# A change to a kernel

A Trainium2 kernel in raw Bass. Each change is traced through the code before it is run; then its result is given, and at the end why.

## The inputs

From the reference program:

~~~python
D_MODEL = 1024
BATCH = 1
SEQ = 256
DEPTH = 2
GRID_W = 64
Q_BLOCK = 128
HEAD_DIM = 64
N_BRANCH = 4
BRANCH_W = 256
MLA_HEADS = 4
MLA_NOPE = 64
MLA_ROPE = 32
MLA_V = 64
MLA_Q_LORA = 192
MLA_KV_LORA = 128
DIL_GROUPS = ((128, 1), (512, 4), (2048, 16))
DIL_N_GROUPS = 3
DIL_HEADS = 4
GQA_Q_HEADS = 4
GQA_KV_HEADS = 2
DIFF_HEADS = 4
DIFF_D = 32
DIFF_V = 64
D_FF = 3584
N_EXPERTS = 8
TOP_K = 2
D_EXPERT = 3584
ROPE_THETA = 10000.0
LN_EPS = 1e-5
RMS_EPS = 1e-6
DIFF_NORM_EPS = 1e-5
DEEPNORM_ALPHA = (2 * DEPTH) ** 0.25
DEEPNORM_BETA = (8 * DEPTH) ** -0.25
IN_SPLITS = (
    MLA_Q_LORA,
    MLA_KV_LORA,
    MLA_ROPE,
    3 * DIL_N_GROUPS * DIL_HEADS * HEAD_DIM,
    GQA_Q_HEADS * HEAD_DIM,
    2 * GQA_KV_HEADS * HEAD_DIM,
    2 * DIFF_HEADS * 2 * DIFF_D,
    DIFF_HEADS * DIFF_V,
    N_BRANCH * D_MODEL,
)
N_IN = sum(IN_SPLITS)
kernel_name = 'hybrid_gated_mixer_encoder'
_drawn_inputs = setup_inputs
def setup_inputs(seed: int = 0) -> dict:
    key = jax.random.key(seed)
    ks = iter(jax.random.split(key, 32))
    L = DEPTH
    n_even = (DEPTH + 1) // 2
    n_odd = DEPTH // 2
    def nrm(shape, scale):
        return jax.random.normal(next(ks), shape, jnp.float32) * scale
    def gain(shape):
        return 1.0 + nrm(shape, 0.02)
    return {
        'x': nrm((BATCH, SEQ, D_MODEL), 1.0),
        'ln_emb_g': gain((D_MODEL,)),
        'ln_emb_b': nrm((D_MODEL,), 0.02),
        'w_in': nrm((L, D_MODEL, N_IN), D_MODEL ** -0.5),
        'b_gate': nrm((L, N_BRANCH, D_MODEL), 0.02),
        'mla_q_norm': gain((L, MLA_Q_LORA)),
        'mla_kv_norm': gain((L, MLA_KV_LORA)),
        'mla_w_uq': nrm((L, MLA_Q_LORA, MLA_HEADS * (MLA_NOPE + MLA_ROPE)), MLA_Q_LORA ** -0.5),
        'mla_w_ukv': nrm((L, MLA_KV_LORA, MLA_HEADS * (MLA_NOPE + MLA_V)), MLA_KV_LORA ** -0.5),
        'gqa_q_norm': gain((L, HEAD_DIM)),
        'gqa_k_norm': gain((L, HEAD_DIM)),
        'diff_lambda': nrm((L, 4, DIFF_D), 0.1),
        'diff_subln': gain((L, DIFF_V)),
        'w_branch': nrm((L, N_BRANCH, BRANCH_W, D_MODEL), BRANCH_W ** -0.5),
        'w_out': nrm((L, D_MODEL, D_MODEL), D_MODEL ** -0.5 * DEEPNORM_BETA),
        'ln1_g': gain((L, D_MODEL)),
        'ln1_b': nrm((L, D_MODEL), 0.02),
        'ffn_w13': nrm((n_even, D_MODEL, 2 * D_FF), D_MODEL ** -0.5),
        'ffn_w2': nrm((n_even, D_FF, D_MODEL), D_FF ** -0.5 * DEEPNORM_BETA),
        'moe_router': nrm((n_odd, D_MODEL, N_EXPERTS), D_MODEL ** -0.5),
        'moe_w13': nrm((n_odd, N_EXPERTS, D_MODEL, 2 * D_EXPERT), D_MODEL ** -0.5),
        'moe_w2': nrm((n_odd, N_EXPERTS, D_EXPERT, D_MODEL), D_EXPERT ** -0.5 * DEEPNORM_BETA),
        'ln2_g': gain((L, D_MODEL)),
        'ln2_b': nrm((L, D_MODEL), 0.02),
    }
def setup_inputs(seed=0):
    import zlib
    import numpy as np
    out = dict(_drawn_inputs(seed))
    spreads = {}
    factors = {'b_gate': 8.0,
     'mla_q_norm': 8.0,
     'mla_kv_norm': 8.0,
     'gqa_q_norm': 8.0,
     'gqa_k_norm': 8.0,
     'diff_subln': 8.0}
    for name, (base, spread) in spreads.items():
        noise = np.random.default_rng([zlib.crc32(name.encode()), seed]).standard_normal(out[name].shape)
        drawn = base * np.exp(spread * noise) if base else spread * noise
        out[name] = jnp.asarray(drawn.astype(out[name].dtype))
    for name, factor in factors.items():
        out[name] = (out[name] * factor).astype(out[name].dtype)
    return out
~~~

## The kernel

This version passes the check below. Parts that the changes do not touch are left out, as marked.

~~~python
import math
from contextlib import ExitStack
import numpy as np
import concourse.bass as bass
from concourse import mybir
F32 = mybir.dt.float32
F32R = mybir.dt.float32r
I32 = mybir.dt.int32
ALU = mybir.AluOpType
ACT = mybir.ActivationFunctionType
AX = mybir.AxisListType
P = 128
D = 1024
S = 256
NT = S // P
DK = D // P
DEPTH = 2
GRID_W = 64
FF = 3584
NE = 8
TOP_K = 2
MAX_ITEMS = NE + 1
NBR = 4
# ... lines 24 to 27 left out
ALPHA = (2 * DEPTH) ** 0.25
LN_EPS, RMS_EPS, DIFF_EPS = 1e-5, 1e-6, 1e-5
FAR = 1e30
HALF = P // 2
# ... lines 32 to 45 left out
SLOTS = [(C_DQK, 512, True), (C_DIFFV, 256, False)] + \
# ... lines 47 to 58 left out
    m, j, half = ORDER[i]
# ... lines 60 to 69 left out
N_PROJ = 2 * len(SLOTS)
N_GATE = 5 * NBR
N_OUT = 4
N_MIX = N_PROJ + N_GATE + N_OUT
MIX_WIDTH = [4 * SLOTS[i // 2][1] for i in range(N_PROJ)] + [CH] * (N_GATE + N_OUT)
assert NX % RAW == 0 and N_MIX % RAW == 0 and NX % SPL == 0 and N_MIX % SPL == 0
def mix_base(l):
    return l * (N_MIX + NX)
DENSE_BASE = N_MIX
MOE_BASE = mix_base(1) + N_MIX
# ... lines 80 to 84 left out
def width_at(i):
    for l in range(DEPTH):
        if mix_base(l) <= i < mix_base(l) + N_MIX:
            return MIX_WIDTH[i - mix_base(l)]
    return CH
BRANCHES = (3, 1, 0, 2)
DIFF, DIL, LATE = range(3)
PARTS = [[("diff", h, t, m) for h in range(4) for t in range(NT) for m in range(2)],
# ... lines 93 to 96 left out
def unit_base(l, part):
    return l * N_UNIT + sum(len(PARTS[q]) for q in range(part))
N_PREP = 6
def side_plan():
    plan = {}
    def put(at, pieces):
        for piece in pieces:
            while at >= 2 * N_PROJ and (at - 2 * N_PROJ) % 10 == 9:
                at += 1
            plan.setdefault(divmod(at, 2), []).append(piece)
            at += 1
        return at
    late = [("unit", LATE, i) for i in range(len(PARTS[LATE]) + 3)]
    dil = [("unit", DIL, i) for i in range(len(PARTS[DIL]) + 3)]
# ... lines 111 to 121 stand in the diff
    at = put(at, [("turn", 3)])
    assert at <= 2 * (N_PROJ + N_GATE) - 2
    return plan
# ... lines 125 to 127 left out
for _l in range(DEPTH):
    for _u in PARTS[DIFF] + PARTS[DIL] + PARTS[LATE]:
# ... lines 130 to 174 left out
def encoder(nc, a):
    with ExitStack() as ctx:
        def sb(name, shape, dt=F32):
            return ctx.enter_context(nc.sbuf_tensor(name, shape, dt))
        def sem(name):
            return ctx.enter_context(nc.semaphore(name))
# ... lines 181 to 189 left out
        small = sb("small", [P, 2048])
        lamp = sb("lamp", [P, 4, 32])
        stat = sb("stat", [P, 96])
# ... lines 193 to 196 left out
        work = sb("work", [P, 13760])
        ps = ctx.enter_context(nc.psum_tensor("banks", [P, 8, 512], F32))
# ... lines 199 to 230 left out
        acc = y
# ... lines 232 to 256 left out
        tiles_of = table(3, NE)
# ... lines 258 to 260 left out
        w_uq0, w_uq1 = small[:, 0:384], small[0:64, 384:768]
        w_ukv = small[:, 768:1280]
        g_q, g_kv = small[:, 1280:1472], small[:, 1472:1600]
        g_gqa, g_sub = small[:, 1600:1984], small[:, 1984:2048]
        chunk_loaded = [sem(f"chunk_loaded{i}") for i in range(RAW)]
# ... lines 266 to 272 stand in the diff
        dve_step = sem("dve_step")
        turned4, turn_hi = sem("turned4"), sem("turn_hi")
        proj_used = [sem("proj_used_act"), sem("proj_used_dve")]
        var_ready, std_ready = sem("var_ready"), sem("std_ready")
        lam_sum, lam_exp = sem("lam_sum"), sem("lam_exp")
        scores, negmax, exps = sem("scores"), sem("negmax"), sem("exps")
        prob_turned, pv_done, out_taken = sem("prob_turned"), sem("pv_done"), sem("out_taken")
        branch_turned, branch_hi, branch_lo = sem("branch_turned"), sem("branch_hi"), sem("branch_lo")
        diff_normed = sem("diff_normed")
        turned_taken = [sem("turned_taken_act"), sem("turned_taken_dve")]
        prep_dve, prep_act, prep_pe = sem("prep_dve"), sem("prep_act"), sem("prep_pe")
        gate_biased, gate_open, branch_used = sem("gate_biased"), sem("gate_open"), sem("branch_used")
        branch_made = sem("branch_made")
        turn_lo, tile_made = sem("turn_lo"), sem("tile_made")
        silu_done, hid_made, hid_turned = sem("silu_done"), sem("hid_made"), sem("hid_turned")
        hidT_hi_done, hidT_lo_done = sem("hidT_hi_done"), sem("hidT_lo_done")
        x_hi_done, x_lo_done = sem("x_hi_done"), sem("x_lo_done")
        y_free, acc_added = sem("y_free"), sem("acc_added")
        picked, gathered, pick_turned, pickT_ready = sem("picked"), sem("gathered"), sem("pick_turned"), sem("pickT_ready")
        scattered = sem("scattered")
        pick_doubled, a_summed = sem("pick_doubled"), sem("a_summed")
        halves_step = sem("halves_step")
        gathered2, x2_hi_done, x2_lo_done = sem("gathered2"), sem("x2_hi_done"), sem("x2_lo_done")
        ln_tile = sem("ln_tile")
        router_hi, router_lo, logits_done = sem("router_hi"), sem("router_lo"), sem("logits_done")
        logits_copied, logits_turned = sem("logits_copied"), sem("logits_turned")
        expo_in, expo_out, sel_done, counted, items_known = sem("expo_in"), sem("expo_out"), sem("sel_done"), sem("counted"), sem("items_known")
        block = ctx.enter_context(nc.Block())
        def bank(i):
            return ps[:, i, :]
        def token_dst(c0, n, t):
            if c0 == 0:
                return cqkv[:, t, :]
            if c0 < C_DV + 768:
# ... lines 307 to 315 stand in the diff
            def __call__(self, ins):
                self.n += 1
                ins.then_inc(self.s, 1)
                self.eng.wait_ge(self.s, self.base + self.n)
        class Phases:
            def __init__(self, eng):
                self.eng, self.n = eng, 0
            def __call__(self):
                self.n += 1
                self.eng.drain().then_inc(phase_done, 1)
                self.eng.wait_ge(phase_done, 3 * self.n)
        @block.sync
# ... lines 328 to 334 stand in the diff
            def load(pos, i, src, width, k):
                static = isinstance(pos, int)
                s = slot_at(pos + i) if static else i % RAW
                if not static:
                    sp.wait_ge(lo_done, pos + (i - RAW + 1))
                elif pos + i >= RAW_MIX:
                    last = [q for q in range(pos + i) if slot_at(q) == s]
                    if last:
                        sp.wait_ge(lo_done, last[-1] + 1)
                    if DENSE_BASE <= pos + i < DENSE_BASE + RAW and s >= RAW_MIX:
                        sp.wait_ge(turned4, 4 * 2)
                dst = raw[:, s, 0:width].rearrange("p (k n) -> p k n", k=k)
                sp.dma_start(dst, src).then_inc(chunk_loaded[s], 16)
            def mixer(l):
                base = mix_base(l)
# ... lines 350 to 353 left out
                for c0, n, _feat in SLOTS:
                    for half in range(2):
                        load(base, i, w_in[:, 4 * half:4 * half + 4, c0:c0 + n], 4 * n, 4)
# ... lines 357 to 359 left out
                for n in BRANCHES:
                    for c in range(2):
                        for half in range(2):
                            c0 = C_GATE + n * D + c * 512
                            load(base, i, w_in[:, 4 * half:4 * half + 4, c0:c0 + 512], CH, 4)
                            i += 1
                    load(base, i, w_br[n], CH, 2)
                    i += 1
                for q in range(N_OUT):
                    load(base, i, w_out[:, 2 * q:2 * q + 2, :], CH, 2)
                    i += 1
            def load_params(l):
                if l == 0:
                    rest = slice(K_ID + P, K_ALL)
                    sp.dma_start(const[:, rest], a["consts"][:, rest]).then_inc(const_loaded, 16)
                sp.wait_ge(ln_tile, NT * (2 * l + 1))
                q = a["mla_w_uq"][l]
                for dst, src in ((lamp[:, :, :], a["diff_lambda"][l].partition_broadcast(P)),
# ... lines 378 to 381 left out
                    sp.dma_start(dst, src).then_inc(params_loaded, 16)
                for hd in range(6):
                    g = a["gqa_q_norm" if hd < 4 else "gqa_k_norm"][l].partition_broadcast(P)
                    sp.dma_start(g_gqa[:, hd * HD:(hd + 1) * HD], g).then_inc(params_loaded, 16)
                if l:
                    sp.wait_ge(lo_done, mix_base(l))
                sp.dma_start(gate_bias, a["b_gate"][l][BRANCHES[0]].partition_broadcast(P)).then_inc(bias_loaded, 16)
# ... lines 389 to 400 left out
            sp.wait_ge(turned4, 4 * 5)
            sp.dma_start(r_raw, a["moe_router"][0].rearrange("(k p) e -> p k e", p=P)).then_inc(router_loaded, 16)
            sp.dma_start(route_k, a["router_consts"]).then_inc(router_loaded, 16)
# ... lines 404 to 406 left out
            sp.wait_ge(items_known, 1)
# ... lines 408 to 413 left out
            for t in range(NT):
                sp.wait_ge(ln_tile, NT * 2 * DEPTH + t + 1)
                sp.dma_start(out[t], h[:, t, :]).then_inc(stored, 16)
            sp.wait_ge(stored, 16 * NT)
        @block.tensor
        def _(pe):
            phase = Phases(pe)
# ... lines 421 to 430 left out
            def turn(src, after):
                for b in range(4):
                    t, half = b // 2, b % 2
                    pe.wait_ge(ln_tile, NT * after + t + 1)
                    for i in range(4):
                        c = (4 * half + i) * P
                        mm = pe.transpose(bank(b)[:, i * P:(i + 1) * P], src[:, t, c:c + P], ident)
# ... lines 438 to 447 left out
            def side(l, i, half):
                for piece in SIDE.get((i, half), []):
                    if piece[0] == "unit":
                        unit(l, piece[1], piece[2])
                    elif piece[0] == "prep":
                        prepare(l, piece[1])
                    elif piece[0] == "turn":
                        turn_branch(l, piece[1])
            def project(l):
                base = mix_base(l)
                for s, (c0, n, feat) in enumerate(SLOTS):
                    b0 = 2 * (s % 2)
                    if s >= 2:
# ... lines 461 to 466 stand in the diff
                                k, first, last = 4 * half + kk, half == 0 and kk == 0, half == 1 and kk == 3
                                if feat:
# ... lines 469 to 478 left out
                                side(l, 2 * s + half, 0)
                        mm.then_inc(chunk_used, 1)
# ... lines 481 to 490 stand in the diff
                for k in range(2):
                    for t in range(NT):
# ... lines 493 to 514 left out
            def unit(l, part, i):
                us, base = PARTS[part], unit_base(l, part)
                turned = i - 2 if 2 <= i < len(us) + 2 else None
                if turned is not None:
                    u, kind = base + turned, us[turned][0]
# ... lines 520 to 523 left out
                    if turns_before(l, part, i):
                        pe.wait_ge(branch_lo, turns_before(l, part, i))
                    if kind == "dil" and i >= 4:
                        pe.wait_ge(out_taken, base + i - 3)
# ... lines 528 to 531 left out
                if i < len(us):
                    u, kind = base + i, us[i][0]
                    if i == 0:
# ... lines 535 to 537 left out
                        else:
                            for e in range(2):
                                pe.wait_ge(proj_used[e], l * len(SLOTS) + (SLOTS_DIFF if part == DIFF else SLOTS_DIL))
# ... lines 541 to 563 left out
            def prepare(l, stage):
                if stage == 1:
                    pe.wait_ge(prep_dve, 5 * l + 1)
                    pe.wait_ge(exps, unit_base(l, LATE))
# ... lines 568 to 571 left out
                if stage == 2:
                    pe.wait_ge(params_loaded, 16 * N_PARAM * (l + 1))
                    pe.wait_ge(branch_lo, 4 * l + 2)
# ... lines 575 to 602 left out
            def gates(l):
                base = mix_base(l)
                for q, n in enumerate(BRANCHES):
# ... lines 606 to 625 left out
                    pe.wait_ge(branch_lo, 4 * l + q + 1)
# ... lines 627 to 640 left out
            def output(l):
                base = mix_base(l)
                for q in range(N_OUT):
                    if q % 2 == 0:
                        pe.wait_ge(turn_lo, 4 * (3 * l + 1) + q + 2)
# ... lines 646 to 671 left out
            def expert(pos, g, tiles, item=None, packed=False):
# ... lines 673 to 680 left out
                for i, (m, j, half) in enumerate(ORDER):
# ... lines 682 to 717 left out
                    else:
                        if half == 0:
                            pe.wait_ge(hidT_lo_done, g * NB + (j + 1))
                        for t in range(tiles):
                            for kk in range(2):
                                for c in range(2):
                                    w = slice(kk * D + c * 512, kk * D + (c + 1) * 512)
# ... lines 725 to 746 left out
            def route():
# ... lines 748 to 762 left out
                pe.matmul(bank(3)[:, 0:NE], ones, sel[:, 0, :], start=True, stop=False)
                pe.matmul(bank(3)[:, 0:NE], tri, sel[:, 1, :], start=False, stop=True)
                pe.matmul(bank(4)[:, 0:NE], ones, sel[:, 0, :], start=True, stop=False)
# ... lines 766 to 778 stand in the diff
            mixer(1)
            route()
            phase()
# ... lines 782 to 785 left out
            with pe.Fori(0, items) as item:
# ... lines 787 to 789 left out
                    expert(pos, g, 1, item)
                with pe.Else():
                    with pe.If(kind == 1):
# ... lines 793 to 799 stand in the diff
            def split(pos, i, width=CH):
                q = i % SPL
                if isinstance(pos, int):
# ... lines 803 to 817 left out
            def load_gains(g, b):
                act.dma_start(small[:, 0:D], g.partition_broadcast(P)).then_inc(gains_loaded, 16)
                act.dma_start(small[:, D:2 * D], b.partition_broadcast(P)).then_inc(gains_loaded, 16)
            def norm_std(n):
                act.activation(stat[:, 94:95], ident[:, 0:1], ACT.Sqrt)
                act.wait_ge(var_ready, n + 1)
                act.activation(stat[:, 16:32], stat[:, 0:16], ACT.Sqrt).then_inc(std_ready, 1)
            def ahead(i):
                split(0, i + AHEAD, width_at(i + AHEAD))
            def side(l, i, half):
                for piece in SIDE.get((i, half), []):
                    if piece[0] == "unit":
                        unit(l, piece[1], piece[2])
                    elif piece[0] == "prep":
                        prepare(l, piece[1])
                    elif piece[0] == "turn":
# ... lines 834 to 837 left out
                    elif piece[0] == "diff_var":
                        norm_std(VAR_PREP[l])
                    elif piece[0] == "prep_var":
                        norm_std(VAR_PREP[l] + 1)
                    elif piece[0] == "lambda":
                        act.wait_ge(lam_sum, l + 1)
                        act.activation(stat[:, 50:52], stat[:, 48:50], ACT.Exp).then_inc(lam_exp, 1)
            def project(l):
                base = mix_base(l)
                for s, (c0, n, feat) in enumerate(SLOTS):
                    for half in range(2):
                        ahead(base + 2 * s + half)
                        side(l, 2 * s + half, 0)
                        if half:
                            b0 = 2 * (s % 2)
                            act.wait_ge(chunk_used, base + 2 * s + 2)
# ... lines 854 to 861 left out
            def unit(l, part, i):
                us, base = PARTS[part], unit_base(l, part)
                if i < len(us):
# ... lines 865 to 869 left out
                    src = bank(4 + i % 2)[:, 0:n] if part == LATE else prob[:, i % 3, 0:n]
                    act.activation(prob[:, i % 3, 0:n], src, ACT.Exp, bias=stat[:, 32 + i % 2:33 + i % 2],
                                   scale=scale_of(kind), accum_out=stat[:, 36 + i % 4:37 + i % 4]).then_inc(exps, 1)
# ... lines 873 to 906 left out
            def gates(l):
                base = mix_base(l)
# ... lines 909 to 925 left out
            def take_x(item, tile, banks, at_, ready, slots=P):
                for r in range(2):
                    act.wait_ge(at_, 2 * item + (r + 1))
                    act.activation(xT_hi[:, 4 * r:4 * r + 4, tile * P:tile * P + slots],
                                   bank(banks + r).rearrange("p (k s) -> p k s", k=4)[:, :, 0:slots], ACT.Copy).then_inc(ready, 1)
            def expert(pos, g, tiles, item=None, packed=False):
# ... lines 932 to 934 left out
                if moe and not one:
                    take_x(item, 1, 6, gathered2, x2_hi_done, HALF if packed else P)
                    act.wait_ge(pick_turned, item + 1)
                    act.activation(pick_gT, bank(3).rearrange("p (i t) -> p i t", i=2), ACT.Copy).then_inc(pickT_ready, 1)
                for i, (m, j, half) in enumerate(ORDER):
                    if moe:
                        split(pos, i + AHEAD)
                    else:
                        ahead(pos + i)
                    if (m, half) == ("a", 1):
# ... lines 945 to 947 left out
                        for t in range(tiles):
                            if packed and t:
                                act.wait_ge(a_summed, item * NB + (j + 1))
                                last = act.activation(silu[0:HALF, t, :], silu[0:HALF, t, :], ACT.Silu)
# ... lines 952 to 955 left out
                    if jt is not None:
                        act.wait_ge(hid_turned, g * NB + (jt + 1))
                        for t in range(tiles):
                            n = HALF if packed and t else P
                            src = bank(7 if one else 2 + t).rearrange("p (k s) -> p k s", k=4)
                            last = act.activation(hidT_hi[jt % 2 if one else t][:, :, 0:n], src[:, :, 0:n], ACT.Copy)
# ... lines 962 to 971 left out
            def route():
                act.wait_ge(logits_done, 1)
                act.activation(logitT[0:2 * NE, :], bank(0)[0:2 * NE, 0:S], ACT.Copy).then_inc(logits_copied, 1)
                act.wait_ge(expo_in, 1)
                for t in range(NT):
# ... lines 977 to 983 stand in the diff
                load_gains(a["ln1_g"][l], a["ln1_b"][l])
                if l == DEPTH - 1:
                    act.wait_ge(router_loaded, 32)
                    act.activation(r_split[:, :, 0:NE], r_raw, ACT.Copy).then_inc(router_hi, 1)
# ... lines 988 to 994 stand in the diff
                split(0, q)
            mixer(0)
            load_gains(a["ln2_g"][0], a["ln2_b"][0])
            expert(DENSE_BASE, 0, 2)
            norm_std(VAR_PREP[0] + 3)
# ... lines 1000 to 1002 left out
            phase()
# ... lines 1004 to 1006 left out
            with act.Fori(0, items) as item:
# ... lines 1008 to 1012 left out
                with act.Else():
                    with act.If(kind == 1):
# ... lines 1015 to 1021 stand in the diff
                act.wait_ge(chunk_loaded[s], past + 16 * (LOADS[s] + 1))
                act.activation(landed[:, s:s + 1], raw[:, s, 0:1], ACT.Copy)
        @block.vector
        def _(dve):
            phase = Phases(dve)
# ... lines 1027 to 1032 left out
            def ahead(i):
                split(0, i + AHEAD, width_at(i + AHEAD))
            def take_turned(n, dst_hi, dst_lo, first=0):
                for b in range(4):
# ... lines 1037 to 1039 left out
                    dve.tensor_tensor(dst_lo[x], bank(first + b).rearrange("p (k t) -> p k t", k=4),
                                      dst_hi[x].bitcast(F32), ALU.subtract).then_inc(turn_lo, 1)
            def std(n):
                dve.wait_ge(std_ready, n + 1)
                r, v = stat[:, 16:32], stat[:, 0:16]
                step(dve.reciprocal(r, r))
                step(dve.tensor_tensor(v, v, r, ALU.mult))
# ... lines 1047 to 1058 stand in the diff
                step(dve.memset(stat[:, 0:16], 1.0))
                dve.tensor_scalar(stat[:, 0:2], stat[:, 81:84:2], LN_EPS, None, ALU.add).then_inc(var_ready, 1)
                std(n)
                if gains_at:
                    dve.wait_ge(gains_loaded, 32 * gains_at)
# ... lines 1064 to 1070 stand in the diff
            def side(l, i, half):
                for piece in SIDE.get((i, half), []):
                    if piece[0] == "unit":
                        unit(l, piece[1], piece[2])
                    elif piece[0] == "prep":
                        prepare(l, piece[1])
                    elif piece[0] == "turn":
                        n = BRANCHES[piece[1]]
                        dve.wait_ge(branch_hi, 4 * l + piece[1] + 1)
                        dve.tensor_tensor(brT_lo[:, 2 * n:2 * n + 2, :], bank(6).rearrange("p (k t) -> p k t", k=2),
                                          brT_hi[:, 2 * n:2 * n + 2, :].bitcast(F32), ALU.subtract).then_inc(branch_lo, 1)
# ... lines 1082 to 1089 left out
            def project(l):
                base = mix_base(l)
                for s, (c0, n, feat) in enumerate(SLOTS):
                    for half in range(2):
                        side(l, 2 * s + half, 0)
                        ahead(base + 2 * s + half)
                        if half:
                            b1 = 2 * (s % 2) + 1
                            dve.wait_ge(chunk_used, base + 2 * s + 2)
# ... lines 1099 to 1105 left out
            def diff_lambda(l):
# ... lines 1107 to 1111 left out
                dve.tensor_reduce(stat[:, 48:50], prod, AX.X, ALU.add).then_inc(lam_sum, 1)
                dve.wait_ge(lam_exp, l + 1)
                step(dve.tensor_tensor(stat[:, 52:53], stat[:, 51:52], stat[:, 50:51], ALU.subtract))
                step(dve.tensor_scalar(stat[:, 52:53], stat[:, 52:53], -init, None, ALU.add))
            def unit(l, part, i):
                us, base = PARTS[part], unit_base(l, part)
# ... lines 1118 to 1169 left out
            def prep_var(l):
# ... lines 1171 to 1180 left out
                dve.tensor_scalar(stat[:, 4:16], stat[:, 4:16], 1.0 / HD, RMS_EPS, ALU.mult, ALU.add).then_inc(var_ready, 1)
# ... lines 1182 to 1237 left out
            def diff_var(l):
                sq = prob[:, 0, 0:512].rearrange("p (t n) -> p t n", t=NT)
                yd = y[:, :, 3 * BW:4 * BW]
                step(dve.memset(stat[:, 0:16], 1.0))
                step(dve.tensor_tensor(sq, yd, yd, ALU.mult))
                step(dve.tensor_reduce(stat[:, 0:8], sq.rearrange("p t (h d) -> p (t h) d", d=HD), AX.X, ALU.add))
                dve.tensor_scalar(stat[:, 0:8], stat[:, 0:8], 1.0 / HD, DIFF_EPS, ALU.mult, ALU.add).then_inc(var_ready, 1)
            def diff_norm(l):
                init = 0.8 - 0.6 * math.exp(-0.3 * l)
                std(VAR_PREP[l])
                for t in range(NT):
                    yt = y[:, t, 3 * BW:4 * BW].rearrange("p (h d) -> p h d", d=HD)
                    rs = stat[:, 16 + 4 * t:20 + 4 * t].unsqueeze(2).to_broadcast([P, 4, HD])
# ... lines 1251 to 1254 left out
            def take_branch(l, q, c):
                for t in range(NT):
                    dst = mixed[:, t, c * 512:(c + 1) * 512]
                    if (c, t) == (1, 1):
                        dve.wait_ge(chunk_used, mix_base(l) + N_PROJ + 5 * q + 5)
# ... lines 1260 to 1264 left out
                    else:
                        pr = gate_pr[:, t, :]
                        step(dve.tensor_tensor(pr, gate_sb[:, 2 * c + t, :], bank(2 * c + t), ALU.mult))
                        dve.tensor_tensor(dst, dst, pr, ALU.add).then_inc(branch_used, 1)
            def gates(l):
                base = mix_base(l)
                for i in range(N_GATE):
# ... lines 1272 to 1278 stand in the diff
                        dve.wait_ge(bias_loaded, 16 * (NBR * l + q + 1))
                        for t in range(NT):
                            dve.tensor_tensor(gate_sb[:, 2 * c + t, :], bank(2 * c + t),
                                              gate_bias[:, c * 512:(c + 1) * 512], ALU.add).then_inc(gate_biased, 1)
                    if i % 5 == 4:
                        take_branch(l, q, 1)
                    side(l, N_PROJ + i, 1)
            def output(l):
                for q in range(N_OUT):
                    ahead(mix_base(l) + N_PROJ + N_GATE + q)
# ... lines 1289 to 1295 left out
            def take_x(item, tile, banks, at_, ready, packed=False):
                n, t0 = HALF if packed else P, tile * P
                for r in range(2):
                    k = slice(4 * r, 4 * r + 4)
                    lo = xT_hi[:, k, t0 + HALF:t0 + P] if packed else xT_lo[:, k, t0:t0 + P]
                    dve.wait_ge(at_, 2 * item + (r + 1))
                    dve.tensor_tensor(lo, bank(banks + r).rearrange("p (k s) -> p k s", k=4)[:, :, 0:n],
                                      xT_hi[:, k, t0:t0 + n].bitcast(F32), ALU.subtract).then_inc(ready, 1)
            def expert(pos, g, tiles, item=None, packed=False):
                one, moe = tiles == 1, item is not None
                if moe and one:
                    dve.engine_nop().then_inc(x2_lo_done, 2)
                if moe and packed:
                    for t in range(NT):
                        last = dve.tensor_copy(pick_g[:, t, P + HALF:2 * P], pick_g[:, t, P:P + HALF])
# ... lines 1311 to 1317 left out
                for i, (m, j, half) in enumerate(ORDER):
                    if moe:
                        split(pos, i + AHEAD)
                    else:
                        ahead(pos + i)
                    if packed and (m, half) == ("a", 1):
                        dve.wait_ge(chunk_used, pos + (i + 1))
                        part = silu[0:HALF, 1, :]
                        dve.tensor_copy(part, bank(1)[HALF:P, :]).then_inc(halves_step, 1)
                        dve.wait_ge(halves_step, item * (3 * NB) + (3 * j + 1))
                        dve.tensor_tensor(part, part, bank(1)[0:HALF, :], ALU.add).then_inc(a_summed, 1)
                    if (m, half) == ("b", 1):
                        dve.wait_ge(chunk_used, pos + (i + 1))
                        dve.wait_ge(silu_done, g * NB + (j + 1))
                        for t in range(tiles):
                            if packed and t:
                                part = hid[0:HALF, t, :]
                                dve.tensor_copy(part, bank(3)[HALF:P, :]).then_inc(halves_step, 1)
                                dve.wait_ge(halves_step, item * (3 * NB) + (3 * j + 2))
                                dve.tensor_tensor(part, part, bank(3)[0:HALF, :], ALU.add).then_inc(halves_step, 1)
                                dve.wait_ge(halves_step, item * (3 * NB) + (3 * j + 3))
                                last = dve.tensor_tensor(part, part, silu[0:HALF, t, :], ALU.mult)
# ... lines 1340 to 1343 left out
                    if jt is not None:
                        dve.wait_ge(hidT_hi_done, g * NB + (jt + 1))
                        for t in range(tiles):
                            o = jt % 2 if one else t
                            n = HALF if packed and t else P
                            lo = hidT_hi[o][:, :, HALF:P] if packed and t else hidT_lo[o]
                            src = bank(7 if one else 2 + t).rearrange("p (k s) -> p k s", k=4)
                            last = dve.tensor_tensor(lo, src[:, :, 0:n], hidT_hi[o][:, :, 0:n].bitcast(F32), ALU.subtract)
# ... lines 1352 to 1355 left out
                if moe:
# ... lines 1357 to 1361 left out
                    for t in range(NT):
                        for c in range(2):
                            x = acc[:, t, c * 512:(c + 1) * 512]
# ... lines 1365 to 1370 stand in the diff
                step(dve.tensor_tensor(logit, logit, parts[:, :, 1, :], ALU.add))
                step(dve.tensor_reduce(stat[:, 40:42], logit, AX.X, ALU.max, negate=True))
                dve.engine_nop().then_inc(expo_in, 1)
# ... lines 1374 to 1376 left out
                step(dve.tensor_tensor(cmp_a.rearrange("p t (e f) -> p t e f", e=NE), other, this, ALU.is_gt))
                step(dve.tensor_tensor(cmp_b.rearrange("p t (e f) -> p t e f", e=NE), other, this, ALU.is_equal))
                step(dve.tensor_tensor(cmp_b, cmp_b, tie, ALU.mult))
                step(dve.tensor_tensor(cmp_a, cmp_a, cmp_b, ALU.add))
                step(dve.tensor_reduce(rank, cmp_a.rearrange("p t (e f) -> p t e f", e=NE), AX.X, ALU.add))
# ... lines 1382 to 1385 left out
                step(dve.tensor_reduce(stat[:, 42:44], expo, AX.X, ALU.add))
                step(dve.reciprocal(stat[:, 42:44], stat[:, 42:44]))
                step(dve.tensor_tensor(gate, expo, stat[:, 42:44].unsqueeze(2).to_broadcast([P, NT, NE]), ALU.mult))
                step(dve.tensor_scalar(slot, sel, -NOWHERE, NOWHERE, ALU.mult, ALU.add))
                dve.wait_ge(counted, 1)
                for t in range(NT):
# ... lines 1392 to 1399 stand in the diff
                    step(dve.tensor_tensor(ends[:, e:e + 1], ends[:, e - 1:e], ends[:, e:e + 1], ALU.add))
                number = route_k[:, R_ITEM:R_ALL].rearrange("p (i e) -> p i e", e=NE)
                step(dve.tensor_tensor(item_tmp, ends.unsqueeze(1).to_broadcast([P, MAX_ITEMS, NE]), number, ALU.is_le))
                step(dve.tensor_reduce(item_e, item_tmp, AX.X, ALU.add))
# ... lines 1404 to 1409 left out
                step(dve.tensor_reduce(item_sg, item_four, AX.X, ALU.add))
                step(dve.tensor_tensor(item_tmp, item_hot, tiles_of[:, 1, :].unsqueeze(1).to_broadcast([P, MAX_ITEMS, NE]),
                                       ALU.mult))
                step(dve.tensor_reduce(item_k, item_tmp, AX.X, ALU.add))
                step(dve.tensor_copy(item_kind[0:1, :], item_k[0:1, :]))
# ... lines 1415 to 1432 stand in the diff
                project(l)
                gates(l)
                take_turned(3 * l + 1, actT_hi, actT_lo, 4)
                if l == DEPTH - 1:
# ... lines 1437 to 1451 stand in the diff
            layernorm(VAR_PREP[0] + 3, 2, lambda t: residual(t, 2, DENSE_BASE + NX, 4))
            mixer(1)
            route()
            phase()
# ... lines 1456 to 1458 left out
            with dve.Fori(0, items) as item:
# ... lines 1460 to 1463 left out
                with dve.Else():
                    with dve.If(kind == 1):
# ... lines 1466 to 1473 stand in the diff
       "gqa_q_norm", "gqa_k_norm", "diff_lambda", "diff_subln", "w_branch", "w_out", "ln1_g", "ln1_b",
       "ffn_w13", "ffn_w2", "moe_router", "moe_w13", "moe_w2", "ln2_g", "ln2_b"]
def kernel(**inputs):
# ... lines 1477 to 1487 left out
    args["out"] = nc.dram_tensor("out_h", (1, S, D), _mybir.dt.from_np(_np.dtype("float32")), kind="ExternalOutput").ap()
# ... lines 1489 to 1491 left out
~~~

## The check

Each version is built for the chip and then run in the instruction-level simulator with its race detector on. The run must end, and the outputs must be finite and agree with the reference within bounds. A version can fail by a data race, a semaphore race, a deadlock, NaN or inf, wrong values, a read of memory that it has not written, or a refusal by the build. The simulator fills memory that was never written with NaN and refuses most reads of bytes that still belong to an earlier tile. The race detector takes semaphore waits and drains, with what follows from them, as order. Queue order serves between TensorE's matmuls and transposes, except in the row-tile case below; on another engine it does not order a compute instruction's write after an earlier compute instruction's read, whatever the distance. It also counts as data races, when nothing orders them, two engines on one PSUM bank and 32-partition quadrant, reads included; two matmuls from different row tiles of one tiling mode into one bank and quadrant; and two Pool instructions in which different Q7 cores both read or both write the same 16 partitions, the cores being counted from each operand's start partition. A wait on an engine's compute instruction covers its earlier compute instructions. Most reads of SBUF or PSUM bytes last written under another tensor's name are refused, padding included.

## Change 1, to the kernel above

~~~diff
--- before.py
+++ after.py
@@ -111,11 +111,10 @@
     put(3, [("lambda",)])
     at = put(4 * SLOTS_DIFF, [("unit", DIFF, i) for i in range(len(PARTS[DIFF]) + 3)] + [("diff_var",), ("diff_norm",)])
     at = put(max(at, 4 * SLOTS_DIL), dil[:1])
-    put(at, [("turn", 0)])
     at = put(at, dil[1:])
     at = put(at, [("prep_var",), ("prep", 0)])
-    put(at - 1, [("turn", 1)])
-    at = put(at + 1, [("prep", 1)])
+    put(at - 1, [("turn", 0)])
+    at = put(at, [("turn", 1), ("prep", 1)])
     at = put(at, [("prep", 2), ("prep", 3)])
     at = put(at, [("prep", 4), ("prep", 5)])
     at = put(at + 1, late[:11] + [("turn", 2)] + late[11:])
@@ -266,7 +265,8 @@
         hi_done, lo_done = sem("hi_done"), sem("lo_done")
         chunk_used = sem("chunk_used")
         phase_done = sem("phase_done")
-        x_loaded, start_loaded, gains_loaded = sem("x_loaded"), sem("start_loaded"), sem("gains_loaded")
+        start_loaded, gains_loaded = sem("start_loaded"), sem("gains_loaded")
+        x_loaded = [sem(f"x_loaded{t}") for t in range(NT)]
         ident_loaded, const_loaded = sem("ident_loaded"), sem("const_loaded")
         params_loaded, bias_loaded = sem("params_loaded"), sem("bias_loaded")
         router_loaded, stored = sem("router_loaded"), sem("stored")
@@ -307,9 +307,7 @@
                 return dilv[:, t, c0 - C_DV:c0 - C_DV + n]
             return gqa[:, t, :] if c0 == C_DV + 768 else diffv[:, t, :]
         def turns_before(l, part, i):
-            if part == DIL and i < 2:
-                return 4 * l
-            return 4 * l + (0, 1, 3 if i >= 11 else 2)[part]
+            return 4 * l + (0, 0, 3 if i >= 11 else 2)[part]
         class Steps:
             def __init__(self, eng, s, base=0):
                 self.eng, self.s, self.base, self.n = eng, s, base, 0
@@ -328,7 +326,7 @@
         def _(sp):
             x = a["x"][0].rearrange("(t p) d -> t p d", p=P)
             for t in range(NT):
-                sp.dma_start(h[:, t, :], x[t]).then_inc(x_loaded, 16)
+                sp.dma_start(h[:, t, :], x[t]).then_inc(x_loaded[t], 16)
             sp.dma_start(ident, a["consts"][:, K_ID:K_ID + P]).then_inc(ident_loaded, 16)
             sp.dma_start(small[:, 0:D], a["ln_emb_g"].partition_broadcast(P)).then_inc(start_loaded, 16)
             sp.dma_start(small[:, D:2 * D], a["ln_emb_b"].partition_broadcast(P)).then_inc(start_loaded, 16)
@@ -461,6 +459,8 @@
                         for q in range(2):
                             pe.wait_ge(proj_used[q], l * len(SLOTS) + s - 1)
                     for half in range(2):
+                        if s == 0:
+                            pe.wait_ge(turn_lo, 4 * 3 * l + 3 + half)
                         hi, lo = chunk(base, 2 * s + half)
                         for o in range(4 if feat else NT):
                             for kk in range(4):
@@ -481,10 +481,12 @@
                         side(l, 2 * s + half, 1)
             def turn_branch(l, q):
                 n = BRANCHES[q]
-                units_done = unit_base(l, (DIFF, DIL, LATE, LATE)[q]) + (16, 8, 8, 16)[q]
+                units_done = unit_base(l, (DIL, DIL, LATE, LATE)[q]) + (8, 8, 8, 16)[q]
                 pe.wait_ge(out_taken, units_done)
                 if q == 0:
                     pe.wait_ge(diff_normed, l + 1)
+                if q == 1:
+                    pe.wait_ge(branch_lo, 4 * l + 1)
                 for e in range(2):
                     if EVACS[units_done][e]:
                         pe.wait_ge(turned_taken[e], EVACS[units_done][e])
@@ -766,13 +768,12 @@
                 pe.matmul(bank(4)[:, 0:NE], ones, sel[:, 1, :], start=False, stop=True).then_inc(counted, 1)
             def mixer(l):
                 turn(h, 2 * l)
-                phase()
                 project(l)
                 gates(l)
                 turn_mixed(l)
                 output(l)
                 turn(h, 2 * l + 1)
-                phase()
+                pe.wait_ge(turn_lo, 4 * (3 * l + 3))
             pe.wait_ge(ident_loaded, 16)
             mixer(0)
             expert(DENSE_BASE, 0, 2)
@@ -793,7 +794,6 @@
                         expert(pos, g, 2, item, packed=True)
                     with pe.Else():
                         expert(pos, g, 2, item)
-            phase()
         @block.scalar
         def _(act):
             phase = Phases(act)
@@ -977,7 +977,6 @@
                     act.activation(expo[:, t, :], logit[:, t, :], ACT.Exp, bias=stat[:, 40 + t:41 + t]).then_inc(expo_out, 1)
             def mixer(l):
                 take_turned(3 * l, actT_hi)
-                phase()
                 project(l)
                 gates(l)
                 take_turned(3 * l + 1, actT_hi, 4)
@@ -988,7 +987,6 @@
                 output(l)
                 norm_std(VAR_PREP[l] + 2)
                 take_turned(3 * l + 2, actT_hi)
-                phase()
             act.wait_ge(ident_loaded, 16)
             norm_std(0)
             for q in range(AHEAD):
@@ -1015,7 +1013,6 @@
                         expert(pos, g, 2, item, packed=True)
                     with act.Else():
                         expert(pos, g, 2, item)
-            phase()
             norm_std(VAR_PREP[1] + 3)
             past = act.snap(items * (16 * NX // RAW))
             for s in range(RAW):
@@ -1047,12 +1044,12 @@
                 step(dve.tensor_tensor(v, v, r, ALU.mult))
                 step(dve.tensor_scalar(v, v, -0.5, 1.5, ALU.mult, ALU.add))
                 step(dve.tensor_tensor(r, r, v, ALU.mult))
-            def layernorm(n, gains_at, add=None):
+            def layernorm(n, gains_at, add=None, src=h):
                 for t in range(NT):
                     if add is not None:
                         add(t)
                     for c in range(2):
-                        last = dve.bn_stats(stat[:, 56 + 12 * t + 6 * c:62 + 12 * t + 6 * c], h[:, t, c * 512:(c + 1) * 512])
+                        last = dve.bn_stats(stat[:, 56 + 12 * t + 6 * c:62 + 12 * t + 6 * c], src[:, t, c * 512:(c + 1) * 512])
                 step(last)
                 for t in range(NT):
                     step(dve.bn_aggr(stat[:, 80 + 2 * t:82 + 2 * t], stat[:, 56 + 12 * t:68 + 12 * t]))
@@ -1064,7 +1061,7 @@
                 else:
                     dve.wait_ge(start_loaded, 32)
                 for t in range(NT):
-                    step(dve.scalar_tensor_tensor(h[:, t, :], h[:, t, :], stat[:, 80 + 2 * t:81 + 2 * t], small[:, 0:D],
+                    step(dve.scalar_tensor_tensor(h[:, t, :], src[:, t, :], stat[:, 80 + 2 * t:81 + 2 * t], small[:, 0:D],
                                                   ALU.subtract, ALU.mult))
                     dve.scalar_tensor_tensor(h[:, t, :], h[:, t, :], stat[:, 16 + t:17 + t], small[:, D:2 * D],
                                              ALU.mult, ALU.add).then_inc(ln_tile, 1)
@@ -1272,7 +1269,8 @@
                     if i % 5 == 4:
                         take_branch(l, i // 5, 0)
                     side(l, N_PROJ + i, 0)
-                    ahead(base + N_PROJ + i)
+                    if i < N_GATE - 1:
+                        ahead(base + N_PROJ + i)
                     q, c = i // 5, (i % 5) // 2
                     if i % 5 in (1, 3):
                         dve.wait_ge(chunk_used, base + N_PROJ + i + 1)
@@ -1365,6 +1363,8 @@
                             dve.wait_ge(scattered, 4 * item + (2 * t + c + 1))
                             dve.tensor_tensor(x, x, bank(2 + 2 * t + c), ALU.add).then_inc(acc_added, 1)
             def route():
+                for t in range(NT):
+                    step(dve.tensor_scalar(acc[:, t, :], h[:, t, :], ALPHA, None, ALU.mult))
                 dve.wait_ge(logits_turned, 1)
                 parts = bank(1)[:, 0:4 * NE].rearrange("p (t w e) -> p t w e", t=NT, w=2)
                 step(dve.tensor_copy(logit, parts[:, :, 0, :]))
@@ -1392,8 +1392,8 @@
                     step(dve.tensor_tensor(slot[:, t, :], slot[:, t, :], bank(2 + t)[:, 0:NE], ALU.add))
                 step(dve.tensor_scalar(tiles_of[:, 0, :], bank(4)[:, 0:NE], 0.0, None, ALU.is_gt))
                 step(dve.memset(tiles_of[:, 0, 0:1], 1.0))
-                step(dve.tensor_scalar(tiles_of[:, 1, :], bank(4)[:, 0:NE], 52.0, None, ALU.is_gt))
-                step(dve.tensor_scalar(tiles_of[:, 2, :], bank(4)[:, 0:NE], 80.0, None, ALU.is_gt))
+                step(dve.tensor_scalar(tiles_of[:, 1, :], bank(4)[:, 0:NE], float(P), None, ALU.is_gt))
+                step(dve.tensor_scalar(tiles_of[:, 2, :], bank(4)[:, 0:NE], float(P + HALF), None, ALU.is_gt))
                 step(dve.tensor_tensor(tiles_of[:, 1, :], tiles_of[:, 1, :], tiles_of[:, 2, :], ALU.add))
                 step(dve.tensor_copy(ends, tiles_of[:, 0, :]))
                 for e in range(1, NE):
@@ -1415,18 +1415,16 @@
                 step(dve.tensor_scalar(item_expert[0:1, :], item_e[0:1, :], float(NE - 1), None, ALU.min))
                 dve.tensor_copy(n_items[0:1, 0:1], ends[0:1, NE - 1:NE]).then_inc(items_known, 1)
             def residual(t, made, used, banks):
-                if banks is not None and t == 0:
+                if t == 0:
                     dve.wait_ge(tile_made, made)
-                if banks is not None and t == 1:
+                else:
                     dve.wait_ge(chunk_used, used)
                 for c in range(2):
                     w = slice(c * 512, (c + 1) * 512)
-                    src = acc[:, t, w] if banks is None else bank(banks + 2 * t + c)
-                    last = dve.scalar_tensor_tensor(h[:, t, w], h[:, t, w], ALPHA, src, ALU.mult, ALU.add)
+                    last = dve.scalar_tensor_tensor(h[:, t, w], h[:, t, w], ALPHA, bank(banks + 2 * t + c), ALU.mult, ALU.add)
                 step(last)
             def mixer(l):
                 take_turned(3 * l, actT_hi, actT_lo)
-                phase()
                 if l == 0:
                     split(0, 1)
                     dve.wait_ge(const_loaded, 16)
@@ -1437,15 +1435,13 @@
                     dve.wait_ge(router_hi, 1)
                     dve.tensor_tensor(r_split[:, :, NE:2 * NE], r_raw, r_split[:, :, 0:NE].bitcast(F32),
                                       ALU.subtract).then_inc(router_lo, 1)
-                    step(dve.memset(acc, 0.0))
+                ahead(mix_base(l) + N_PROJ + N_GATE - 1)
                 output(l)
                 layernorm(VAR_PREP[l] + 2, 2 * l + 1,
                           lambda t: residual(t, 2 * l + 1, mix_base(l) + N_MIX, 0))
                 take_turned(3 * l + 2, actT_hi, actT_lo)
-                phase()
             dve.engine_nop().then_inc(acc_added, 1)
-            dve.wait_ge(x_loaded, 16 * NT)
-            layernorm(0, 0)
+            layernorm(0, 0, lambda t: dve.wait_ge(x_loaded[t], 16))
             split(0, 0)
             mixer(0)
             expert(DENSE_BASE, 0, 2)
@@ -1466,8 +1462,7 @@
                         expert(pos, g, 2, item, packed=True)
                     with dve.Else():
                         expert(pos, g, 2, item)
-            phase()
-            layernorm(VAR_PREP[1] + 3, 4, lambda t: residual(t, None, None, None))
+            layernorm(VAR_PREP[1] + 3, 4, src=acc)
 N_PARAM = 13
 VAR_PREP = [1, 5]
 INS = ["x", "ln_emb_g", "ln_emb_b", "w_in", "b_gate", "mla_q_norm", "mla_kv_norm", "mla_w_uq", "mla_w_ukv",
~~~

### Trace

1. The hunks in order.
- `side_plan`: ("turn",0) moves from after `dil[:1]` to just before ("turn",1).
- `x_loaded`: one semaphore becomes NT semaphores.
- `turns_before`: DIL is now 4l for every i.
- SP: each x DMA increments its own `x_loaded[t]`.
- PE `project`: new waits on `turn_lo` at s == 0.
- PE `turn_branch`: q = 0 now waits for all DIL units, and q = 1 gains a `branch_lo` wait (bank 6).
- PE, ACT and DVE: the two `phase()` calls in `mixer` and the one after the item loop go. PE gains a wait for `turn_lo` 4*(3l+3).
- `layernorm`: gains `src`.
- DVE `gates`: the last `ahead` moves behind `take_turned(3l+1)`.
- `route`: acc (which is y) is set to ALPHA*h, replacing the memset and the final `residual`.
- Item thresholds: 52 and 80 become 128 and 192.
- First layernorm: waits per tile. Last layernorm: reads acc.

2. Phase counts. Each engine keeps one `phase()`, the one after `route()`. It drains, increments and waits for 3*1. Three engines give exactly 3, so the count is consistent.

3. Can the projection read actT too early? Each turn fills banks 0..3 in the order (t0,h0), (t0,h1), (t1,h0), (t1,h1). Half 0 of the projection needs k 0..3 for both tiles, which are banks 0 and 2. That is the third `turn_lo`, 12l+3; half 1 needs 12l+4. The new wait `4 * 3 * l + 3 + half` gives 3 and 4 for l = 0, and 15 and 16 for l = 1. Slot 0 starts at bank `b0 = 0`, and banks 0 to 2 are evacuated at count 3. ACT's hi copy precedes each DVE lo subtraction, because the subtraction waits for `turn_hi`. Slot 1 starts at bank 2, after the half 1 wait. Closed.

4. End of `mixer`. `pe.wait_ge(turn_lo, 4 * (3 * l + 3))` is 12 and then 24, the totals after three turns per layer. The dense expert and `route` therefore start on PE with banks 0..3 evacuated and actT complete. ACT may run `load_gains` over `small` early. Its `take_turned(3l+2)` needs PE transposes that waited for both `ln_tile` increments, so the DVE reads of the gains are finished. Closed by `pe.wait_ge(ln_tile, NT * after + t + 1)`.

5. Positions of the turns. The non-gate columns total 3936. Reading the slots as 2 for DIFF, 5 for DIL and 2 late gives N_PROJ = 18; part of the table is left out. DIFF takes 19 pieces from 8, then `diff_var` at 27 and `diff_norm` at 28. DIL takes 29..39, `prep_var` 40 and prep 0 41. Turn 0 lands at 41, turn 1 at 42 and prep 1 at 43, where prep 1 was before. 41 is gate chunk 2, half 1. Branch 0 is first needed at gate chunk 4 through `branch_lo, 4 * l + q + 1`. Turn 0 comes first, so there is no cycle.

6. Bank 6 between the turns. Turn 0 waits for `out_taken` of DIL+8 and for `turned_taken`. Turn 1 waits for `branch_lo` 4l+1, incremented by the DVE subtraction that last reads bank 6 for turn 0. Prep stage 2 waits for 4l+2. DIL units now all come before turn 0, so 4l suffices for them. Whether `prep_var` scratch touches y's last quarter is in lines left out.

7. Does the moved `ahead` starve PE? It splits chunk N_GATE-1+AHEAD of the mixer tail. `take_turned(3l+1)` needs only gate chunks, the last of which was split by an earlier `ahead` when AHEAD is at least 1. Output consumes the moved chunk afterwards. AHEAD itself is not printed, but no cycle appears.

8. Loads of x. `lambda t: dve.wait_ge(x_loaded[t], 16)` runs before tile t's `bn_stats`. Each DMA has its own semaphore and the full 16 means landed. Closed.

9. Thresholds. Up to 128 tokens use one tile, 129..192 the packed form (128 + 64), and above 192 two tiles. Each capacity covers its range, and the item count derives from the same table.

10. acc in `route`. The h it reads was published by `ln_tile`, and DVE already waited on PE turns that depend on it. Each ALPHA write uses `step`, so later adds see it. The old memset already held the same buffer through `route`, so its lifetime is not new. acc then holds ALPHA*h plus the expert sums, which is what the removed `residual` formed.

11. Inside the loop: `dve.wait_ge(scattered, 4 * item + (2 * t + c + 1))`, then `dve.tensor_tensor(x, x, bank(2 + 2 * t + c), ALU.add).then_inc(acc_added, 1)`. The last item issues four such writes, the final one to acc[:, 1, 512:1024]. Nothing follows in `expert`, since the next line is `def route()`.

12. What comes after the loop? It was `phase()`, which contains `self.eng.drain()` and a wait. Now it is directly `layernorm(VAR_PREP[1] + 3, 4, src=acc)`. Its `add` is None, so its first instructions are `bn_stats(..., src[:, t, c * 512:(c + 1) * 512])` on acc. Is there a wait between the last add and the `bn_stats` of the same bytes? The four `bn_stats` have none; `step(last)` comes after them. DVE nowhere waits on `acc_added` in the printed lines. The later `scattered` waits could cover the earlier adds only if PE's scatter waited on them, and nothing at all follows the fourth add. The Trainium skill's VectorE page states that the DRAIN between ops does not make a same-engine read-after-write safe and that a semaphore is needed. The loop and If exits are sequencer branches; no drain in them is printed.

13. Does anything else cover it? ACT's `norm_std` waits for `var_ready`, which comes later. Across items the same bytes are re-read only after the next `scattered` wait, which fits PE waiting on `acc_added`; the exit has no such next wait. The `ln_tile` and store paths come later still. The old version also read acc through `residual`, but behind the drain.

14. Weighing. The turns, projection waits, thresholds and early x tiles all close. The final `bn_stats` on acc follows an unfenced DVE write on every schedule. The forecast is a data race on acc (y) between the last item's `tensor_tensor` add and the last layernorm's `bn_stats`. The remaining doubt is whether the loop's exit itself drains the engine.

Verdict before the run: it fails with a data race (chance of passing: 27 in 100).

### Result

The version failed with a data race.

~~~text
RaceCondition: Single-core race (core 0)
READ(work) without proper synchronization with prior op WRITE(work) which is DVE instruction #1664, but this READ is only synchronized with DVE instructions through #1661.
Prior Instruction I-14137 : DVE TensorTensor wait:S[scattered]>=R[DVE_tmp_14134] out=[dt.float32@work_set+7872:[[13760, 128], [1, 512]]] in=[dt.float32@work_set+7872:[[13760, 128], [1, 512]], dt.float32@banks_set+1024:[[4096, 128], [1, 512]]] op=AluOpType.add  update:S[acc_added]++1
Current Instruction I-14463 : DVE BNStats out=[dt.float32@stat_set+56:[[96, 128], [1, 6]]] in=[dt.float32@work_set+7872:[[13760, 128], [1, 512]]] 
~~~

## Trying a fix

Steps 12 and 13 found this. `work_set+7872` with PSUM operand `banks_set+1024` (bank 2) is the t = 0, c = 0 add; `stat_set+56` is the first `bn_stats`. DVE #1664 is unfenced, since order reaches only #1661. A DVE completion wait is needed before the last `layernorm`.

~~~diff
--- before.py
+++ after.py
@@ -1463,4 +1463,5 @@
                     with dve.Else():
                         expert(pos, g, 2, item)
+            step(dve.drain())
             layernorm(VAR_PREP[1] + 3, 4, src=acc)
 N_PARAM = 13
~~~

The drain follows all four adds of the last item, and `step` makes DVE wait for the drain's own increment before any `bn_stats`. `Steps` counts it once, outside the loop, so later step targets stay consistent. No other engine has to arrive, so no cycle appears. What remains is a fault behind the removed final `phase()` on ACT, perhaps in `landed` or `stat`, whose left-out lines hide their earlier users; the printed waits make that unlikely. Chance of passing: 85 in 100.

The patched version passed the check.

The run confirms that `step(dve.drain())` closes the race and that no second fault shows in the check; the patched version was not run on a chip. It cures the fault and keeps the whole change, since ACT and PE still do not meet DVE there. A DVE wait on `acc_added` for the item total would be another place to mend.

## Why change 1 failed

On DVE, the check takes only waits and drains as order, not the queue, so a read after the same engine's write needs one of them. Before the change, `self.eng.drain().then_inc(phase_done, 1)` and the wait inside `phase()` protected these lines.

Harm on a chip is unclear. The VectorE page measures stale same-engine reads between consecutive ops and says one intervening DVE op removes them. By issue order three DVE ops lie between each add and its matching `bn_stats`. The same page says AWS's compiler still treats such a read as needing a semaphore.

The trace in hindsight. Step 12 decided it: "Is there a wait between the last add and the `bn_stats` of the same bytes? The four `bn_stats` have none".

One statement there is too strong: "a semaphore is needed". The VectorE page lists three things that each remove the measured stale read: a semaphore, one intervening DVE op, or strict ordering. Here three adds or `bn_stats` separate each pair.

The result settles the doubt about whether the loop exit drains: for the checker it gives no order. It also settles step 12's doubt about earlier adds, since even the add for t = 0, c = 0 is uncovered.

Steps 5, 6 and 7 rest on left-out lines: the slot counts, the `prep_var` scratch and `AHEAD`. The patched version passed, so no second fault was hidden behind the race in the check.

To carry over. When a change removes a `phase()` with a drain, or redirects the read that followed it, list each buffer that any engine, the same one included, read or wrote before it, and find the wait or drain that now orders the next conflicting read or write. The check does not accept VectorE queue order for a read after a write.
